# A change to a kernel

A Trainium2 kernel in raw Bass. Each change is traced through the code before it is run; then its result is given, and at the end why.

## The inputs

From the reference program:

~~~python
D_MODEL = 1024
BATCH = 1
SEQ = 512
DEPTH = 1
SSM_WIDTH = D_MODEL // 2
SSM_GROUP = 16
SSM_GROUPS = SSM_WIDTH // SSM_GROUP
SSM_STATE = 64
NSA_HEADS = 8
NSA_KV_GROUPS = 2
HEADS_PER_GROUP = NSA_HEADS // NSA_KV_GROUPS
HEAD_DIM = 64
NSA_WIDTH = NSA_HEADS * HEAD_DIM
CMP_STRIDE = 16
CMP_BLOCK = 2 * CMP_STRIDE
CMP_HIDDEN = 2 * HEAD_DIM
SEL_BLOCK = 64
SEL_TOP_K = 16
WINDOW = 512
Q_BLOCK = 128
D_FF = 4 * D_MODEL
N_MIXERS = 2
KV_WIDTH = 3 * 2 * NSA_KV_GROUPS * HEAD_DIM
IN_WIDTH = SSM_WIDTH + NSA_WIDTH + KV_WIDTH + 3 * NSA_HEADS + N_MIXERS * D_MODEL
EPS = 1e-6
NEG_INF = -1e30
FORCE_BONUS = 1e4
GRID_W = 64
CTX_LEN = 256
D_MIX = D_MODEL
ML_HEADS = 4
ML_HEAD_DIM = 128
ML_WIDTH = ML_HEADS * ML_HEAD_DIM
HG_HEADS = 4
HG_HEAD_DIM = 128
HG_WIDTH = HG_HEADS * HG_HEAD_DIM
ML_COLS = 4 * ML_WIDTH + 4 * ML_HEADS
HG_COLS = 5 * HG_WIDTH
IN_COLS = ML_COLS + HG_COLS
CONV_W = 3
D_FF_2 = 2816
ML_CHUNK = 64
HG_CHUNK = 32
N_MOD = 6
F32 = jnp.float32
def setup_inputs(seed=0):
    out = dict(first_inputs(seed))
    for name, value in second_inputs(seed + 1).items():
        if name != "x":
            out[name + "_2"] = value
    return out
def setup_inputs(seed=0):
    import zlib
    import numpy as np
    out = dict(_drawn_inputs(seed))
    spreads = {}
    factors = {'norm1_g': 6.871,
     'ssm_a_re': 200.0,
     'ssm_a_im': 67.976,
     'ssm_log_dt': 71.592,
     'ssm_b_re': 139.16,
     'ssm_b_im': 132.656,
     'ssm_c_re': 136.72,
     'ssm_c_im': 132.408,
     'ssm_b_glu': 62.05,
     'cmp_pe_k': 8.0,
     'cmp_pe_v': 2.999,
     'q_norm_g': 8.0,
     'k_norm_g': 8.0,
     'norm2_g': 3.147,
     'ctx_2': 5.391,
     'b_mod_2': 2.895,
     'norm1_w_2': 4.337,
     'mlstm_norm_w_2': 56.096,
     'hgrn_lb_logits_2': 24.356,
     'hgrn_norm_w_2': 4.666,
     'c_ctx_2': 4.317,
     'mlstm_conv_w_2': 5.318,
     'norm2_w_2': 8.0}
    for name, (base, spread) in spreads.items():
        noise = np.random.default_rng([zlib.crc32(name.encode()), seed]).standard_normal(out[name].shape)
        drawn = base * np.exp(spread * noise) if base else spread * noise
        out[name] = __import__('jax').numpy.asarray(drawn.astype(out[name].dtype))
    for name, factor in factors.items():
        out[name] = (out[name] * factor).astype(out[name].dtype)
    return out
~~~

## The kernel

This version passes the check below. Parts that the changes do not touch are left out, as marked.

~~~python
import concourse.bass as bass
# ... lines 2 to 7 stand in the diff
AX = mybir.AxisListType
ds = bass.ds
P = 128
T, C, D = 512, 256, 1024
S = C + T
TT, CT, DT = T // P, C // P, D // P
ST = CT + TT
EPS = 1e-6
GROUPS, GROUP, STATE = 32, 16, 64
STEP = P // GROUP
CHUNKS = T // STEP
UT = GROUPS * GROUP // P
HEADS, HD = 8, 64
# ... lines 21 to 24 left out
FF = 4 * D
FT = FF // P
FAR = 2.56e32
MH = 4
FF2 = 2816
F2T = FF2 // P
TAPS = 9
GRID_W, ROWS = 64, 8
# ... lines 33 to 44 left out
VEC0 = VEC["mlstm_conv_w_2"]
# ... lines 46 to 58 stand in the diff
        out[name] = at
        at += n
    return out
T0, C0 = offsets(TILES), offsets(CHUNK_OF)
BANKS, SLOTS = 4, 2
# ... lines 64 to 70 left out
TURN_B = 0.0019350051879882812
# ... lines 72 to 77 stand in the diff
LEVELS = (64, 32, 16, 8, 4, 2, 1)
# ... lines 79 to 81 left out
class Steps:
    def __init__(self, eng, sem):
        self.eng, self.sem, self.base, self.n = eng, sem, 0, 0
# ... lines 85 to 92 left out
    def enter(self, i, steps):
        self.start, self.steps = self.base + self.n, steps
        self.base, self.n = self.start + i * steps, 0
    def leave(self, rounds):
        assert self.n == self.steps, f"{self.n} steps, not {self.steps}"
        self.base, self.n = self.start + rounds * self.steps, 0
def two_block_program(nc, a, out):
    ctx = ExitStack()
# ... lines 101 to 106 stand in the diff
        mean_d = sb("mean_d", [P, P])
# ... lines 108 to 117 left out
        ffn_taps = sb("ffn_taps", [P, TAPS * 2 * F2T])
# ... lines 119 to 122 left out
        wv2 = sb("wv2", [P, HD])
# ... lines 124 to 129 stand in the diff
        rstd = sb("rstd", [P, T])
        root = sb("root", [P, 2, T])
# ... lines 132 to 137 stand in the diff
            for k in shape:
                n *= k
            v = arena[:, at:at + n]
            names = "abcd"[:len(shape)]
            if len(shape) > 1:
                v = v.rearrange(f"p ({' '.join(names)}) -> p {' '.join(names)}",
                                **{k: s for k, s in zip(names[1:], shape[1:])})
            return v
        K = 1024
# ... lines 147 to 163 left out
        AT = 8 * K + GROUPS * (STEP + 1) * GROUP
# ... lines 165 to 176 left out
        AT2 = AT + 12 * K + S5_TERMS * GROUPS + K
# ... lines 178 to 193 left out
        N = AT + 2 * K
# ... lines 195 to 198 left out
        bias = area(N + 7 * K, 2, T)
# ... lines 200 to 207 left out
        y_nsa = area(4 * K, 4, T)
# ... lines 209 to 216 stand in the diff
        ml_k = area(4 * K, MH, S)
# ... lines 218 to 220 left out
        at = 15 * K + MH * SUMS
# ... lines 222 to 239 left out
        at = W2 + CT * T + TT * T // 2 + 2 * TT * P
        y_tok = area(at, TT, P)
        squared = area(at + TT * P, TT, P)
        at = W2 + 6 * S
# ... lines 244 to 256 left out
        h_tok = area(W3 + 4 * T + S, TT, P)
# ... lines 258 to 266 stand in the diff
        def unit_tiles(u):
# ... lines 268 to 275 left out
        banks = [ctx.enter_context(nc.psum_tensor(f"bank{i}", [P, T], F32)) for i in range(8)]
        acc = banks[:BANKS]
# ... lines 278 to 283 left out
        loaded = [sem(f"chunk_loaded{i}") for i in range(SLOTS)]
        chunk_used = sem("chunk_used")
        acc_full = sem("acc_full")
# ... lines 287 to 291 left out
        rstd_ready, h_ready = sem("rstd_ready"), sem("h_ready")
# ... lines 293 to 298 left out
        silu_ready, mod_full, mod_out, mod_in, mod_flipped, mod_ready = (
            sem(n) for n in ("silu_ready", "mod_full", "mod_out", "mod_in", "mod_flipped", "mod_ready"))
        mod_stored = [sem(f"mod_stored{k}") for k in range(2)]
        kv_in, blocks_ready = sem("kv_in"), sem("blocks_ready")
        hid_full, hid_ready, kc_full, kc_sq, kc_mean, kc_ready, vc_full, vc_ready = (
            sem(n) for n in ("hid_full", "hid_ready", "kc_full", "kc_sq", "kc_mean", "kc_ready", "vc_full", "vc_ready"))
        qk_sq, qk_rstd, k_normed, k_dup = (sem(n) for n in ("qk_sq", "qk_rstd", "k_normed", "k_dup"))
# ... lines 306 to 313 stand in the diff
            sem(n) for n in ("g16_ready", "rows_in", "neg_ready", "ln_ready", "rows_ready", "max_out", "cols_ready"))
        lb_logit, lb_sig, lb_ready, same_ready, ones_ready = (
            sem(n) for n in ("lb_logit", "lb_sig", "lb_ready", "same_ready", "ones_ready"))
        z_ctx, z_ready, f_ready, logf_ready, sums_ready, sums_kept = (
            sem(n) for n in ("z_ctx", "z_ready", "f_ready", "logf_ready", "sums_ready", "sums_kept"))
        diff_ready, exp_ready, kq_ready, hg_o, hg_rstd, hg_y, hg_flipped, hg_done = (
            sem(n) for n in ("diff_ready", "exp_ready", "kq_ready", "hg_o", "hg_rstd", "hg_y", "hg_flipped", "hg_done"))
# ... lines 321 to 327 stand in the diff
            return vrows[VEC[name] - at:VEC[name] - at + n, tile, 0:src.shape[1]], src
# ... lines 329 to 337 left out
        for h in range(2):
            half = slice(h * HD, (h + 1) * HD)
# ... lines 340 to 356 left out
        small_loads = [(w_gate[:], a["w_in"][0][:, gate_at:gate_at + 3 * HEADS].rearrange("(k p) n -> p k n", p=P)),
                       (w_mgate[:], a["w_in_2"][0][:, mgate_at:mgate_at + 4 * MH].rearrange("(k p) n -> p k n", p=P)),
# ... lines 359 to 364 stand in the diff
                .rearrange("p (k g n) -> p k g n", k=n, g=KVG)
        block = ctx.enter_context(nc.Block())
        def full(eng, t, more=0):
            eng.wait_ge(acc_full, t + 1 + more)
        def copied(eng, t, more=0):
            eng.wait_ge(acc_out[t % BANKS], t // BANKS + 1 + more)
        def out_of(t, ins):
            ins.then_inc(acc_out[t % BANKS], 1)
        cells = iter(range(2, 24))
        def free(eng, place, n=1):
            cell = tick[:, next(cells)].unsqueeze(1)
            (eng.copy(cell, zero[:]) if eng is nc.scalar else eng.memset(cell, 0.0)).then_inc(place, n)
        def vcol(name, k=0):
# ... lines 378 to 386 stand in the diff
                dst = ring[:, n % SLOTS, 0:DT * width].rearrange("p (k n) -> p k n", n=width)
                src = w[:, at:at + width] if isinstance(at, int) else w[:, ds(at, width)]
                src = src.rearrange("(k p) n -> p k n", p=P)
                half = DT // 2
                load(n, (dst[:, :half], src[:, :half]), (dst[:, half:], src[:, half:]), **kw)
# ... lines 392 to 395 left out
            width = 2 * P
# ... lines 397 to 412 left out
            dst = ring[:, g % SLOTS, :].rearrange("p (k n) -> p k n", k=UT)
            load(g, (dst[:, 0:2], w_glu[:, 0:2]), (dst[:, 2:4], w_glu[:, 2:4]))
            gates_at = gate_at + 3 * HEADS
            with sp.Fori(0, DT) as i:
                for m, w in enumerate((a["w_proj_ssm"], a["w_proj_nsa"])):
                    n = C0["merge"] + m
                    dst = ring[:, n % SLOTS, 0:12 * P].rearrange("p (k n) -> p k n", n=P)
                    load(n, (dst[:, 0:DT], w_in[:, ds(i * P + gates_at + m * D, P)].rearrange("(k p) n -> p k n", p=P)),
                         (dst[:, DT:], w[0][:, ds(i * P, P)].rearrange("(k p) n -> p k n", p=P)), i=i, per=2)
            def whole(name, w, chunks):
                with sp.Fori(0, chunks // 2) as i:
# ... lines 424 to 433 stand in the diff
                for k in range(2):
# ... lines 435 to 445 stand in the diff
            with sp.Fori(0, MH) as i:
                for k in range(2):
                    columns(C0["ml_in"] + k, w_in2, i * P + k * MH * P, P, i=i, per=2)
            with sp.Fori(0, MH) as i:
                for k in range(2):
                    n = C0["ml_o"] + k
                    dst = ring[:, n % SLOTS, 0:DT // 2 * P].rearrange("p (k n) -> p k n", n=P)
# ... lines 453 to 468 stand in the diff
                    copied(sp, T0["final"] + 2 * t + k)
                sp.dma_start(out_v[:, t], out_tok[:, t]).then_inc(stored, 16)
            sp.wait_ge(stored, 16 * TT)
        @block.gpsimd
        def _(pool):
# ... lines 474 to 587 left out
            with pool.Fori(0, MH) as i:
# ... lines 589 to 591 left out
                for n in range(2 * TT):
# ... lines 593 to 595 left out
                    else:
# ... lines 597 to 608 stand in the diff
                if t >= BANKS:
                    pe.wait_ge(acc_out[t % BANKS], t // BANKS + more)
            def arrived(n, more=0):
                pe.wait_ge(loaded[n % SLOTS], 32 * (n // SLOTS + 1) + 32 * more)
            def slot(n, k=DT):
                return ring[:, n % SLOTS, :].rearrange("p (k n) -> p k n", k=k)
# ... lines 615 to 816 left out
            with pe.Fori(0, DT) as i:
                for m in range(2):
# ... lines 819 to 821 left out
                    for j, (at, kt, src) in enumerate(((0, DT, hT), (DT, 4, (y_ssm, y_nsa)[m]))):
                        t = T0["merge"] + 2 * m + j
                        claim(t, i)
                        for k in range(kt):
                            ins = pe.matmul(acc[t % BANKS][:], w[:, at + k, :], src[:, k, :], start=k == 0, stop=k == kt - 1)
                            if j == 0 and k == 0:
                                ins.then_inc(chunk_used, 1)
                        ins.then_inc(acc_full, 1)
            def looped(name, src, rounds):
                with pe.Fori(0, rounds) as i:
                    for k in range(2):
                        linear(T0[name] + 2 * k, C0[name] + k, src, i=i, tile_rounds=1, slot_rounds=1)
# ... lines 834 to 858 stand in the diff
            pe.wait_ge(ctx_in, 16)
# ... lines 860 to 993 left out
            with pe.Fori(0, MH) as i:
# ... lines 995 to 1028 left out
                ins.then_inc(acc_full, 1)
            for b in range(MH * 8 - 4, MH * 8):
                copied(pe, T0["ml"] + b)
# ... lines 1032 to 1065 stand in the diff
                for k in range(2):
                    b = T0["final"] + 2 * t + k
                    claim(b)
                    for c in range(4):
                        ins = flip(acc[b % BANKS][:, c * P:(c + 1) * P], hT[:, 4 * k + c, t * P:(t + 1) * P])
                    ins.then_inc(acc_full, 1)
        @block.scalar
        def _(sc):
# ... lines 1074 to 1195 left out
            with sc.Fori(0, KVG) as gi:
                def exps(n):
# ... lines 1198 to 1203 left out
                    for m in range(2):
                        ins = sc.activation(prob[:, n % 2, m, 0:w], score[:, n % 2, m, 0:w], ACT.Exp,
                                            bias=st[:, 4 + m:5 + m], accum_out=st[:, 7 + m:8 + m])
                    ins.then_inc(prob_ready, 1)
                exps(0)
                for n in range(QUERIES):
# ... lines 1210 to 1214 left out
                        sc.wait_ge(o_full, gi * QUERIES + n - 1)
# ... lines 1216 to 1221 stand in the diff
                  .then_inc(gelu_done, 1)
# ... lines 1223 to 1227 left out
            for m in range(UT):
                t = T0["glu"] + m
                full(sc, t)
                out_of(t, sc.activation(yT[:, m].rearrange("p s j -> p (s j)"), acc[t % BANKS][:], ACT.Sigmoid,
                                        bias=vcol("ssm_b_glu", m)))
            with sc.Fori(0, DT) as i:
                sc.wait_ge(merged_ready, i + 1)
                for m in range(2):
# ... lines 1236 to 1251 stand in the diff
            for c in range(4):
# ... lines 1253 to 1264 left out
            def shifted(dst, shift, col, scaled):
                for c in range(DT):
                    sc.wait_ge(h_scaled, scaled + c + 1)
                    sc.activation(dst[:, c, :], dst[:, c, :], ACT.Identity, bias=mod[:, shift * DT + c, col:col + 1])\
                      .then_inc(h_ready, 1)
# ... lines 1270 to 1402 left out
            with sc.Fori(0, MH) as i:
# ... lines 1404 to 1416 left out
                for b in range(TT):
                    sc.wait_ge(ml_h, TT * i + b + 1)
                    last = step.mark(sc.activation(squared[:, b, :], h_tok[:, b, :], ACT.Square,
                                                   accum_out=stat2[:, 0, TT + b:TT + b + 1]))
                step.wait(last)
# ... lines 1422 to 1444 stand in the diff
            inverse_root(rstd[:], stat[:]).then_inc(rstd_ready, 1)
# ... lines 1446 to 1451 left out
        def _(ve):
            step = Steps(ve, dve_step)
            def product(out, x, y):
                return ve.tensor_tensor(out, x, y, ALU.mult)
# ... lines 1456 to 1490 left out
            def norm(gain, start):
                ve.wait_ge(rstd_ready, start + 1)
                for c in range(DT):
                    ve.scalar_tensor_tensor(hT[:, c, :], xT[:, c, :], vcol(gain, c), rstd[:], ALU.mult, ALU.mult)\
                      .then_inc(h_ready, 1)
# ... lines 1496 to 1727 left out
            def residual(name, rounds, gain=None):
                with ve.Fori(0, rounds) as i:
                    for k in range(4):
                        t = T0[name] + k
                        full(ve, t, 4 * i)
                        x = xT[:, ds(4 * i + k, 1), :].rearrange("p a n -> p (a n)")
                        if gain is None:
                            out_of(t, ve.tensor_tensor(x, acc[t % BANKS][:], x, ALU.add))
                        else:
                            out_of(t, ve.scalar_tensor_tensor(x, acc[t % BANKS][:], mod[:, ds(gain * DT + k + 4 * i, 1), 0],
                                                              x, ALU.mult, ALU.add))
            def residual_done(name):
# ... lines 1740 to 1756 stand in the diff
            ve.wait_ge(lb_sig, 2)
# ... lines 1758 to 1763 left out
            for k, (name, scale, col) in enumerate((("norm1_w_2", 1, 0), ("norm1_w_2", 1, 1), ("norm2_w_2", 4, 0))):
                last = step.mark(ve.scalar_tensor_tensor(amod[:, k], mod[:, scale * DT:(scale + 1) * DT, col], 1.0,
                                                         vec[:, VEC[name]:VEC[name] + DT], ALU.add, ALU.mult))
            step.wait(last)
            def scaled(dst, src, gain, r):
                for c in range(DT):
                    ve.scalar_tensor_tensor(dst[:, c, :], src[:, c, :], amod[:, gain, c:c + 1], r, ALU.mult, ALU.mult)\
                      .then_inc(h_scaled, 1)
# ... lines 1772 to 1904 left out
            with ve.Fori(0, MH) as i:
# ... lines 1906 to 1952 left out
                out_of(t + 7, ve.scalar_tensor_tensor(ml_q[:, ds(i, 1), :], acc[(t + 7) % BANKS][:].unsqueeze(1),
                                                      vec[:, ds(i + VEC["mlstm_norm_w_2"], 1)], o_sig.unsqueeze(1),
                                                      ALU.mult, ALU.mult))
# ... lines 1956 to 1975 stand in the diff
# ... lines 1976 to 1997 left out
~~~

## The check

Each version is built for the chip and then run in the instruction-level simulator with its race detector on. The run must end, and the outputs must be finite and agree with the reference within bounds. A version can fail by a data race, a semaphore race, a deadlock, NaN or inf, wrong values, a read of memory that it has not written, or a refusal by the build. The simulator fills memory that was never written with NaN and refuses most reads of bytes that still belong to an earlier tile.

## Change 1, to the kernel above

~~~diff
--- before.py
+++ after.py
@@ -2,6 +2,7 @@
 from concourse import mybir
 from contextlib import ExitStack
 F32 = mybir.dt.float32
+F32R = mybir.dt.float32r
 U8 = mybir.dt.uint8
 ACT = mybir.ActivationFunctionType
 ALU = mybir.AluOpType
@@ -46,13 +47,13 @@
 VEC1 = VEC["pe"]
 TILES = (("params", 4), ("x", DT), ("u", UT), ("q", 4), ("kernel", 8), ("bt", 8), ("kv", 6), ("gates", 1),
          ("state", 4), ("v_tok", 2), ("qk_norm", 6), ("y", 4), ("o_nsa", 4), ("glu", UT), ("merge", 32),
-         ("out1", DT), ("up1", FT), ("down1", DT),
+         ("out1", DT), ("up1_0", FT // 2), ("down1_0", DT), ("up1_1", FT // 2), ("down1_1", DT),
          ("ctx", 4), ("gate_rows", 2), ("v2", 12), ("gate_cols", 1), ("hg_in", 16), ("hg", 64), ("ml", 32),
-         ("out2", DT), ("up2", 2 * F2T), ("down2", DT), ("final", 8))
+         ("out2", DT), ("up2_0", 24), ("down2_0", DT), ("up2_1", 20), ("down2_1", DT), ("final", 8))
 CHUNK_OF = (("u", 2), ("q", 2), ("kv", 3), ("mod0", 8), ("cmp", 2), ("mod1", 8), ("mod2", 8), ("glu", 1),
             ("merge", 16), ("out1", 4),
-            ("up1", 16), ("down1", 16), ("v2", 4), ("hg_in", 8), ("ml_in", 8),
-            ("ml_o", 8), ("out2", 4), ("up2", F2T), ("down2", 16))
+            ("up1_0", 8), ("down1_0", 8), ("up1_1", 8), ("down1_1", 8), ("v2", 4), ("hg_in", 8), ("ml_in", 8),
+            ("ml_o", 8), ("out2", 4), ("up2_0", 12), ("down2_0", 8), ("up2_1", 10), ("down2_1", 8))
 def offsets(plan):
     at, out = 0, {}
     for name, n in plan:
@@ -72,6 +73,10 @@
 TURN_C = TWO_PI - TURN_A - TURN_B
 ROUND = 12582912.0
 ATT_STEPS = 136
+SPLITS1 = 32
+SPLIT0 = {name: C0[name] - C0["up1_0"] for name in ("up1_0", "down1_0", "up1_1", "down1_1")}
+SPLIT0.update((name, C0[name] - C0["up2_0"] + SPLITS1) for name in ("up2_0", "down2_0", "up2_1", "down2_1"))
+F2_HALF = (12, 10)
 SEGS = (P + 1) * ST
 SUMS = 2 * SEGS + 16
 PRE_F, SUF_B, PRE_B, CTX_F = (2 * SEGS + k for k in (0, 4, 8, 10))
@@ -101,6 +106,9 @@
     with ctx:
         def sb(name, shape, dt=F32):
             return ctx.enter_context(nc.sbuf_tensor(name, shape, dt))
+        def parts(**shapes):
+            with ExitStack() as shared:
+                return [shared.enter_context(nc.sbuf_tensor(name, [P, *shape], F32R)) for name, shape in shapes.items()]
         def sem(name):
             return ctx.enter_context(nc.semaphore(name))
         ident = sb("ident", [P, P])
@@ -124,6 +132,7 @@
         mod = sb("mod", [P, NMOD * DT, 2])
         silu_c = sb("silu_c", [P, DT, 2])
         xT = sb("xT", [P, DT, T])
+        hT_hi, = parts(hT_hi=(DT, T))
         hT = sb("hT", [P, DT, T])
         ring = sb("ring", [P, SLOTS, DT * 2 * P])
         sq = sb("sq", [P, 2, T])
@@ -132,6 +141,8 @@
         tick = sb("tick", [P, 24])
         zero = sb("zero", [P, 1])
         same = sb("same", [P, len(LEVELS), P], U8)
+        act_hi, act_lo, h_lo, w_hi, w_lo = parts(act_hi=(FT // 2, T), act_lo=(FT // 2, T), h_lo=(DT, T),
+                                                 w_hi=(SLOTS, DT * 2 * P), w_lo=(SLOTS, DT * 2 * P))
         arena = sb("arena", [P, ARENA])
         def area(at, *shape):
             n = 1
@@ -209,8 +220,10 @@
         merged = area(N, DT, T)
         sig = area(N + 4 * K, 2, T)
         prod = area(N + 5 * K, 2, 2, T)
-        act = area(0, FT, T)
-        relu = area(AT2, 4, T)
+        h_new = area(8 * K, DT, T)
+        assert FT * T + DT * T + 2 * SLOTS * DT * 2 * P == 28 * K
+        relu = area(28 * K, 2, T)
+        relu2 = root
         ml_q = area(0, MH, T)
         hg_g = area(2 * K, MH, T)
         y_all = area(0, 2 * MH, T)
@@ -258,9 +271,9 @@
         weight = area(W3 + 5 * T + S, 2, ST, T)
         assert W3 + 5 * T + S + 2 * ST * T <= 15 * K + MH * SUMS
         causal = area(W2, 2, P)
-        act2 = area(0, F2T, T)
-        raw = area(11 * K, 4, T)
-        conv = area(13 * K, 4, T)
+        raw = area(28 * K, 4, T)
+        conv = area(30 * K, 4, T)
+        gated = sq
         out_tok = area(0, TT, D)
         sums_v = sums[:, :, 0:2 * SEGS].rearrange("p h (d a n) -> p h d a n", d=2, a=ST)
         ek, eq, eq_b = sq, root, rstd
@@ -306,8 +319,10 @@
         qn_ready, score_full, cscore_full, score_ready, prob_ready, cprob_ready = (
             sem(n) for n in ("qn_ready", "score_full", "cscore_full", "score_ready", "prob_ready", "cprob_ready"))
         pt_full, pt_out, cpt_out, o_full, o_ready = (sem(n) for n in ("pt_full", "pt_out", "cpt_out", "o_full", "o_ready"))
-        merged_ready, x1_ready, relu_ready, act_ready = (
-            sem(n) for n in ("merged_ready", "x1_ready", "relu_ready", "act_ready"))
+        merged_ready, x1_ready, act_hi_ready, act_ready = (
+            sem(n) for n in ("merged_ready", "x1_ready", "act_hi_ready", "act_ready"))
+        h_new_ready, h_hi_ready = sem("h_new_ready"), sem("h_hi_ready")
+        hi_ready, split_ready, split_used = sem("hi_ready"), sem("split_ready"), sem("split_used")
         stored = sem("stored")
         ctx_in, h_scaled = sem("ctx_in"), sem("h_scaled")
         g16_ready, rows_in, neg_ready, ln_ready, rows_ready, max_out, cols_ready = (
@@ -321,7 +336,8 @@
         max_in, qk_conv, qk_ready, gap_ready, w_ready, p_ready, p_masked, ml_o, ml_h, ml_rstd, ml_y = (
             sem(n) for n in ("max_in", "qk_conv", "qk_ready", "gap_ready", "w_ready", "p_ready", "p_masked", "ml_o",
                              "ml_h", "ml_rstd", "ml_y"))
-        conv_ready, silu2_ready, act2_ready = (sem(n) for n in ("conv_ready", "silu2_ready", "act2_ready"))
+        conv_ready, silu2_ready, gated_ready, gated_hi_ready, act2_ready = (
+            sem(n) for n in ("conv_ready", "silu2_ready", "gated_ready", "gated_hi_ready", "act2_ready"))
         out_ready = sem("out_ready")
         def rows(at, name, src, tile=0):
             n = src.shape[0]
@@ -359,6 +375,8 @@
                        (mgate_b[:], a["mlstm_gate_b_2"].rearrange("a n -> n a")),
                        (wk2[:, 0], a["cmp_wk2"][0]), (wk2[:, 1], a["cmp_wk2"][0]), (wv2[:], a["cmp_wv2"][0])]
         CONSTS = 10 + HEADS
+        def value(part):
+            return part.bitcast(F32)
         def block_cols(kind):
             n = CMP_BLOCK // 2
             return blocks[kind][:].rearrange("p a n -> p (a n)")[:, 0:n * KVG * NCMP]\
@@ -378,9 +396,12 @@
             return vec[:, VEC[name] + k:VEC[name] + k + 1]
         @block.sync
         def _(sp):
-            def load(n, *pairs, i=0, per=0):
-                if n >= SLOTS or per:
-                    sp.wait_ge(chunk_used, n - SLOTS + 1 + i * per)
+            skipped = [0]
+            def load(n, *pairs, i=0, per=0, split=None):
+                if split is not None:
+                    sp.wait_ge(split_ready, split + 1 + i * per)
+                elif n >= SLOTS or per:
+                    sp.wait_ge(chunk_used, n - SLOTS + 1 - skipped[0] + i * per)
                 for dst, src in pairs:
                     sp.dma_start(dst, src).then_inc(loaded[n % SLOTS], 16)
             def columns(n, w, at, width, **kw):
@@ -424,10 +445,21 @@
                     for k in range(2):
                         columns(C0[name] + k, w, i * (2 * width) + k * width, width, i=i, per=2)
             whole("out1", a["w_out"][0], 4)
-            whole("up1", a["w_up"][0], 16)
-            with sp.Fori(0, 4) as i:
-                for k in range(4):
-                    columns(C0["down1"] + k, a["w_down"][0][k * D:(k + 1) * D, :], i * width, width, i=i, per=4)
+            for h in range(2):
+                n, q = C0[f"up1_{h}"], SPLIT0[f"up1_{h}"]
+                w = a["w_up"][0][:, h * FF // 2:(h + 1) * FF // 2]
+                if h == 0:
+                    for k in range(2):
+                        columns(n + k, w, k * width, width)
+                with sp.Fori(1 - h, 4) as i:
+                    for k in range(2):
+                        columns(n + k, w, i * (2 * width) + k * width, width, i=i, per=2, split=q + k - 2)
+                n, q = C0[f"down1_{h}"], SPLIT0[f"down1_{h}"]
+                with sp.Fori(0, 2) as i:
+                    for k in range(4):
+                        w = a["w_down"][0][h * FF // 2 + k % 2 * D:h * FF // 2 + (k % 2 + 1) * D, :]
+                        columns(n + k, w, i * (2 * width) + k // 2 * width, width, i=i, per=4, split=q + k - 2)
+            skipped[0] += SPLITS1 - 1
             w_in2 = a["w_in_2"][0]
             hg_at = mgate_at + 4 * MH
             for m, at in enumerate((hg_at + 3 * MH * P, 2 * MH * P)):
@@ -435,11 +467,12 @@
                     n = C0["v2"] + 2 * m + k
                     dst = ring[:, n % SLOTS, :].rearrange("p (k n) -> p k n", k=DT // 2)
                     src = w_in2[k * D // 2:(k + 1) * D // 2, at:at + MH * P].rearrange("(k p) n -> p k n", p=P)
-                    load(n, (dst[:, 0:2], src[:, 0:2]), (dst[:, 2:4], src[:, 2:4]))
-            def pairs(n, w, ats, i, per):
+                    load(n, (dst[:, 0:2], src[:, 0:2]), (dst[:, 2:4], src[:, 2:4]),
+                         split=SPLITS1 - SLOTS + k if m == 0 else None)
+            def pairs(n, w, ats, i, per, split=None):
                 dst = ring[:, n % SLOTS, :].rearrange("p (m k n) -> p m k n", m=2, k=DT)
                 load(n, *[(dst[:, m], w[:, ds(at, P)].rearrange("(k p) n -> p k n", p=P)) for m, at in enumerate(ats)],
-                     i=i, per=per)
+                     i=i, per=per, split=split)
             with sp.Fori(0, MH) as i:
                 for k, (m0, m1) in enumerate(((0, 1), (2, 4))):
                     pairs(C0["hg_in"] + k, w_in2, [i * P + hg_at + m * MH * P for m in (m0, m1)], i, 2)
@@ -453,16 +486,27 @@
                     src = w_in2[k * D // 2:(k + 1) * D // 2, ds(i * P + 3 * MH * P, P)].rearrange("(k p) n -> p k n", p=P)
                     load(n, (dst[:, 0:2], src[:, 0:2]), (dst[:, 2:4], src[:, 2:4]), i=i, per=2)
             whole("out2", a["w_out_2"][0], 4)
-            with sp.Fori(0, F2T // 2) as i:
-                for k in range(2):
-                    pairs(C0["up2"] + k, a["w_up_2"][0], [i * (2 * P) + k * P + m * FF2 for m in range(2)], i, 2)
-            with sp.Fori(0, 2) as i:
-                for k in range(8):
-                    n, kt = C0["down2"] + k, F2T // 2
-                    dst = ring[:, n % SLOTS, 0:kt * P].rearrange("p (k n) -> p k n", n=P)
-                    src = a["w_down_2"][0][k % 2 * kt * P:(k % 2 + 1) * kt * P, ds(i * (4 * P) + k // 2 * P, P)]
-                    src = src.rearrange("(k p) n -> p k n", p=P)
-                    load(n, (dst[:, 0:6], src[:, 0:6]), (dst[:, 6:kt], src[:, 6:kt]), i=i, per=8)
+            for h, width2 in enumerate(F2_HALF):
+                n, q = C0[f"up2_{h}"], SPLIT0[f"up2_{h}"]
+                def up(i, k, **kw):
+                    at = h * F2_HALF[0] * P + k * P
+                    pairs(n + k, a["w_up_2"][0], [i * (2 * P) + at + m * FF2 for m in range(2)], i, 2, **kw)
+                if h == 0:
+                    with sp.Fori(0, 1) as i:
+                        for k in range(2):
+                            up(i, k)
+                with sp.Fori(1 - h, width2 // 2) as i:
+                    for k in range(2):
+                        up(i, k, split=q + k - 2)
+                n, q = C0[f"down2_{h}"], SPLIT0[f"down2_{h}"]
+                rows2 = slice(h * F2_HALF[0] * P, (h * F2_HALF[0] + width2) * P)
+                with sp.Fori(0, 2) as i:
+                    for k in range(4):
+                        dst = ring[:, (n + k) % SLOTS, 0:width2 * P].rearrange("p (k n) -> p k n", n=P)
+                        src = a["w_down_2"][0][rows2, ds(i * (4 * P) + k * P, P)].rearrange("(k p) n -> p k n", p=P)
+                        half = width2 // 2
+                        load(n + k, (dst[:, :half], src[:, :half]), (dst[:, half:], src[:, half:]), i=i, per=4,
+                             split=q + k - 2)
             out_v = out[0].rearrange("(t p) c -> p t c", p=P)
             for t in range(TT):
                 for k in range(2):
@@ -597,12 +641,48 @@
                         copied(pool, T0["ml"] + 1 + CT + b, 2 * i)
                     w = weight[:, d, CT + b, b * P:(b + 1) * P]
                     pool.tensor_tensor(w, w, causal[:, d], ALU.mult).then_inc(p_masked, 1)
-            free(pool, act2_ready, 2)
-            with pool.Fori(0, F2T // 2) as i:
-                for j in range(2):
-                    pool.wait_ge(silu2_ready, 2 * i + j + 1)
-                    pool.tensor_tensor(act2[:, ds(2 * i + j, 1), :], conv[:, 2 * j].unsqueeze(1),
-                                       conv[:, 2 * j + 1].unsqueeze(1), ALU.mult).then_inc(act2_ready, 1)
+            def low(n, q, more=0):
+                pool.wait_ge(hi_ready, q + 1 + more)
+                pool.tensor_tensor(w_lo[:, n % SLOTS, :], ring[:, n % SLOTS, :], value(w_hi[:, n % SLOTS, :]), ALU.subtract)\
+                    .then_inc(split_ready, 1)
+            for k in range(2):
+                low(C0["up2_0"] + k, SPLITS1 + k)
+            for h, width2 in enumerate(F2_HALF):
+                n, q = C0[f"up2_{h}"], SPLIT0[f"up2_{h}"]
+                done = h * F2_HALF[0]
+                def gate(i, j):
+                    pool.wait_ge(silu2_ready, done + 2 * i + j + 1)
+                    pool.tensor_tensor(gated[:, j], conv[:, 2 * j], conv[:, 2 * j + 1], ALU.mult).then_inc(gated_ready, 1)
+                def gated_low(i, j):
+                    pool.wait_ge(gated_hi_ready, done + 2 * i + j + 1)
+                    pool.tensor_tensor(act_lo[:, ds(2 * i + j, 1), :], gated[:, j].unsqueeze(1),
+                                       value(act_hi[:, ds(2 * i + j, 1), :]), ALU.subtract).then_inc(act2_ready, 1)
+                def round_(i, first):
+                    low(n + 2, q + 2, 2 * i)
+                    if not first:
+                        gated_low(i - 1, 0)
+                        gate(i - 1, 1)
+                    low(n + 3, q + 3, 2 * i)
+                    if not first:
+                        gated_low(i - 1, 1)
+                    gate(i, 0)
+                last = width2 // 2 - 1
+                with pool.Fori(0, 1) as i:
+                    round_(i, True)
+                with pool.Fori(1, last + 1) as i:
+                    round_(i, False)
+                with pool.Fori(last, last + 1) as i:
+                    gated_low(i, 0)
+                    gate(i, 1)
+                    gated_low(i, 1)
+                n, q = C0[f"down2_{h}"], SPLIT0[f"down2_{h}"]
+                if h == 0:
+                    with pool.Fori(0, 2) as i:
+                        for k in range(2, 6):
+                            low(n + k, q + k, 4 * i)
+                else:
+                    for k in range(2, 8):
+                        low(n + k, q + k)
         @block.tensor
         def _(pe):
             def claim(t, more=0):
@@ -834,25 +914,38 @@
             pe.wait_ge(merged_ready, DT + 1)
             looped("out1", merged, 2)
             mean_square(DT + 6, DT, T)
-            pe.wait_ge(h_ready, 2 * DT)
-            looped("up1", hT, 8)
-            pe.wait_ge(act_ready, FT + 4)
-            with pe.Fori(0, 2) as i:
-                for mp in range(2):
+            def product(out, w, x, n, more, q, start, stop):
+                for k, cols in w:
+                    for m, (u, v) in enumerate(((w_hi, x[0]), (w_hi, x[1]), (w_lo, x[0]))):
+                        ins = pe.matmul(out, u[:, n % SLOTS, cols], v[:, k, :],
+                                        start=start and k == w[0][0] and m == 0, stop=stop and k == w[-1][0] and m == 2)
+                        if q and k == w[0][0] and m == 0:
+                            ins.then_inc(split_used, 1)
+                return ins
+            for h in range(2):
+                n, q, t = C0[f"up1_{h}"], SPLIT0[f"up1_{h}"], T0[f"up1_{h}"]
+                with pe.Fori(0, 4) as i:
+                    for c in range(2):
+                        pe.wait_ge(split_ready, q + c + 1 + 2 * i)
+                        for m in range(2):
+                            b = t + 2 * c + m
+                            claim(b, i)
+                            if h == 0 and c == 0 and m == 0:
+                                pe.wait_ge(h_ready, 2 * DT)
+                            w = [(k, slice((2 * k + m) * P, (2 * k + m + 1) * P)) for k in range(DT)]
+                            product(acc[b % BANKS][:], w, (hT_hi, h_lo), n + c, i, m == 0, True, True).then_inc(acc_full, 1)
+                n, q, t = C0[f"down1_{h}"], SPLIT0[f"down1_{h}"], T0[f"down1_{h}"]
+                pe.wait_ge(act_ready, 2 + (h + 1) * FT // 2)
+                with pe.Fori(0, 2) as i:
                     for c in range(4):
-                        n = C0["down1"] + 4 * mp + c
-                        arrived(n, 4 * i)
-                        w = slot(n)
+                        pe.wait_ge(split_ready, q + c + 1 + 4 * i)
                         for m in range(2):
-                            t = T0["down1"] + 2 * mp + m
-                            if c == 0:
-                                claim(t, i)
-                            for k in range(DT):
-                                ins = pe.matmul(acc[t % BANKS][:], w[:, k, m * P:(m + 1) * P], act[:, c * DT + k, :],
-                                                start=c == 0 and k == 0, stop=c == 3 and k == DT - 1)
-                                if m == 0 and k == 0:
-                                    ins.then_inc(chunk_used, 1)
-                            if c == 3:
+                            b = t + c // 2 * 2 + m
+                            if c % 2 == 0:
+                                claim(b, i)
+                            w = [(k + c % 2 * DT, slice((2 * k + m) * P, (2 * k + m + 1) * P)) for k in range(DT)]
+                            ins = product(acc[b % BANKS][:], w, (act_hi, act_lo), n + c, i, m == 0, c % 2 == 0, c % 2 == 1)
+                            if c % 2:
                                 ins.then_inc(acc_full, 1)
             pe.wait_ge(mod_in, 16)
             flip(mod_banks[0][:, 0:2 * NMOD * DT], mod_back[0:2 * NMOD * DT], 2 * NMOD * DT).then_inc(mod_flipped, 1)
@@ -1032,34 +1125,24 @@
             looped("out2", y_all, 2)
             mean_square(norms + 2 * DT, 4 * DT, T)
             pe.wait_ge(h_ready, 5 * DT)
-            with pe.Fori(0, F2T // 2) as i:
-                for j in range(2):
-                    n = C0["up2"] + j
-                    arrived(n, i)
-                    w = ring[:, n % SLOTS, :].rearrange("p (m k n) -> p m k n", m=2, k=DT)
-                    for m in range(2):
-                        t = T0["up2"] + 2 * j + m
-                        claim(t, i)
-                        for k in range(DT):
-                            ins = pe.matmul(acc[t % BANKS][:], w[:, m, k, :], hT[:, k, :], start=k == 0, stop=k == DT - 1)
-                            if m == 0 and k == 0:
-                                ins.then_inc(chunk_used, 1)
-                        ins.then_inc(acc_full, 1)
-            pe.wait_ge(act2_ready, F2T + 2)
-            with pe.Fori(0, 2) as i:
-                for m in range(4):
-                    t = T0["down2"] + m
-                    claim(t, i)
+            for h, width2 in enumerate(F2_HALF):
+                n, q, t = C0[f"up2_{h}"], SPLIT0[f"up2_{h}"], T0[f"up2_{h}"]
+                with pe.Fori(0, width2 // 2) as i:
                     for c in range(2):
-                        n, kt = C0["down2"] + 2 * m + c, F2T // 2
-                        arrived(n, 4 * i)
-                        w = ring[:, n % SLOTS, 0:kt * P].rearrange("p (k n) -> p k n", n=P)
-                        for k in range(kt):
-                            ins = pe.matmul(acc[t % BANKS][:], w[:, k, :], act2[:, c * kt + k, :],
-                                            start=c == 0 and k == 0, stop=c == 1 and k == kt - 1)
-                            if k == 0:
-                                ins.then_inc(chunk_used, 1)
-                    ins.then_inc(acc_full, 1)
+                        pe.wait_ge(split_ready, q + c + 1 + 2 * i)
+                        for m in range(2):
+                            b = t + 2 * c + m
+                            claim(b, i)
+                            w = [(k, slice((m * DT + k) * P, (m * DT + k + 1) * P)) for k in range(DT)]
+                            product(acc[b % BANKS][:], w, (hT_hi, h_lo), n + c, i, m == 0, True, True).then_inc(acc_full, 1)
+                n, q, t = C0[f"down2_{h}"], SPLIT0[f"down2_{h}"], T0[f"down2_{h}"]
+                pe.wait_ge(act2_ready, h * F2_HALF[0] + width2)
+                with pe.Fori(0, 2) as i:
+                    for c in range(4):
+                        pe.wait_ge(split_ready, q + c + 1 + 4 * i)
+                        claim(t + c, i)
+                        w = [(k, slice(k * P, (k + 1) * P)) for k in range(width2)]
+                        product(acc[(t + c) % BANKS][:], w, (act_hi, act_lo), n + c, i, True, True, True).then_inc(acc_full, 1)
             mean_square(norms + 3 * DT, 5 * DT, T)
             pe.wait_ge(out_ready, DT)
             for t in range(TT):
@@ -1216,6 +1299,8 @@
                     sc.copy(cprobT[0:NCMP, n % 2, :], banks[3][0:NCMP, 0:P])
                     sc.copy(probT[:, n % 2, 1, 0:w], banks[6][:, 0:w]).then_inc(pt_out, 1)
                 sc.wait_ge(o_full, gi * QUERIES + QUERIES)
+            for k in range(2):
+                sc.wait_ge(mod_stored[k], 16 + 16 * 12)
             for m in range(UT):
                 sc.wait_ge(y_sum, m + 1)
                 sc.activation(gelu_y[:, m, :].rearrange("p (j s) -> p s j", s=STEP), yT[:, m], ACT.Gelu_apprx_tanh)\
@@ -1236,16 +1321,41 @@
                     t = T0["merge"] + 2 * m
                     full(sc, t, 4 * i)
                     out_of(t, sc.activation(sig[:, m, :], acc[t % BANKS][:], ACT.Sigmoid))
+            def high(n, q, more=0, slots=0, free=False):
+                sc.wait_ge(loaded[n % SLOTS], 32 * (n // SLOTS + 1) + 32 * slots)
+                if not free:
+                    sc.wait_ge(split_used, q + more)
+                sc.copy(w_hi[:, n % SLOTS, :], ring[:, n % SLOTS, :]).then_inc(hi_ready, 1)
+            sc.wait_ge(merged_ready, DT + 1)
+            high(C0["up1_0"], 0, free=True)
             sc.wait_ge(x1_ready, 1)
             squares(xT, T, DT)
             sc.wait_ge(sq_used, 2 * DT)
             inverse_root(rstd[:], stat[:]).then_inc(rstd_ready, 1)
-            with sc.Fori(0, FT // 4) as i:
-                sc.wait_ge(act_ready, 4 * i + 4)
-                for k in range(4):
-                    t = T0["up1"] + k
-                    full(sc, t, 4 * i)
-                    out_of(t, sc.activation(relu[:, k, :], acc[t % BANKS][:], ACT.Relu))
+            for c in range(DT):
+                sc.wait_ge(h_new_ready, c + 1)
+                sc.copy(hT_hi[:, c, :], h_new[:, c, :]).then_inc(h_hi_ready, 1)
+            high(C0["up1_0"] + 1, 1, free=True)
+            for h in range(2):
+                n, q, t = C0[f"up1_{h}"], SPLIT0[f"up1_{h}"], T0[f"up1_{h}"]
+                with sc.Fori(0, 4) as i:
+                    for k in range(4):
+                        full(sc, t + k, 4 * i)
+                        sc.wait_ge(act_ready, 4 * i + FT // 2 * h + k + 1)
+                        out_of(t + k, sc.activation(relu[:, k % 2, :], acc[(t + k) % BANKS][:], ACT.Relu))
+                        copied(sc, t + k, i)
+                        sc.activation(act_hi[:, ds(4 * i + k, 1), :], relu[:, k % 2, :].unsqueeze(1), ACT.Square)\
+                          .then_inc(act_hi_ready, 1)
+                        if k % 2:
+                            high(n + 2 + k // 2, q + 2 + k // 2, 2 * i, i, free=True)
+                n, q = C0[f"down1_{h}"], SPLIT0[f"down1_{h}"]
+                if h == 0:
+                    with sc.Fori(0, 2) as i:
+                        for k in range(2, 6):
+                            high(n + k, q + k, 4 * i, 2 * i)
+                else:
+                    for k in range(2, 8):
+                        high(n + k, q + k)
             sc.wait_ge(lb_logit, 1)
             sc.activation(lb[:, 0], lb[:, 2], ACT.Sigmoid, scale=-1.0).then_inc(lb_sig, 1)
             sc.activation(lb[:, 1], lb[:, 2], ACT.Sigmoid).then_inc(lb_sig, 1)
@@ -1422,23 +1532,64 @@
                 step(sc.activation(stat2[:, 1, TT:], stat2[:, 0, TT:], ACT.Ln, scale=1.0 / P, bias=eps[:]))
                 sc.activation(stat2[:, 2, TT:], stat2[:, 1, TT:], ACT.Exp, scale=-0.5).then_inc(ml_rstd, 1)
                 step.leave(MH)
+            full(sc, T0["out2"])
+            high(C0["up2_0"], SPLITS1, free=True)
             sc.wait_ge(x1_ready, 3)
             squares(xT, T, 4 * DT)
             sc.wait_ge(sq_used, 5 * DT)
             inverse_root(rstd[:], stat[:]).then_inc(rstd_ready, 1)
-            shifted(hT, 3, 0, 2 * DT)
-            with sc.Fori(0, F2T // 2) as i:
-                sc.wait_ge(act2_ready, 2 * i + 2)
-                for k in range(4):
-                    t = T0["up2"] + k
-                    full(sc, t, 4 * i)
-                    sc.wait_ge(conv_ready, 4 * i + k + 1)
-                    sc.copy(raw[:, k], acc[t % BANKS][:])
-                    centre = ffn_taps[:, ds(i * 2 + TAPS // 2 * 2 * F2T + k % 2 * F2T + k // 2, 1)]
-                    out_of(t, sc.mul(conv[:, k], acc[t % BANKS][:], centre))
-                for j in range(2):
-                    sc.wait_ge(conv_ready, 4 * i + 4 + 2 * j + 2)
+            high(C0["up2_0"] + 1, SPLITS1 + 1, free=True)
+            for c in range(DT):
+                sc.wait_ge(h_scaled, 2 * DT + c + 1)
+                step(sc.activation(h_new[:, c, :], h_new[:, c, :], ACT.Identity, bias=mod[:, 3 * DT + c, 0:1]))
+                sc.copy(hT_hi[:, c, :], h_new[:, c, :]).then_inc(h_hi_ready, 1)
+            for h, width2 in enumerate(F2_HALF):
+                n, q, t = C0[f"up2_{h}"], SPLIT0[f"up2_{h}"], T0[f"up2_{h}"]
+                done = h * F2_HALF[0]
+                def copies(i, j, later):
+                    for k in (2 * j, 2 * j + 1):
+                        b = t + k
+                        full(sc, b, 4 * i)
+                        sc.wait_ge(conv_ready, 2 * done + 4 * i + k + 1)
+                        sc.copy(raw[:, k], acc[b % BANKS][:])
+                        if later:
+                            sc.wait_ge(gated_ready, done + 2 * i + j - 1)
+                        centre = TAPS // 2 * 2 * F2T + k % 2 * F2T + j + done
+                        out_of(b, sc.mul(conv[:, k], acc[b % BANKS][:], ffn_taps[:, ds(i * 2 + centre, 1)]))
+                def silu(i, j):
+                    sc.wait_ge(conv_ready, 4 + 2 * done + 4 * i + 2 * j + 2)
                     sc.activation(conv[:, 2 * j], conv[:, 2 * j], ACT.Silu).then_inc(silu2_ready, 1)
+                def gated_high(i, j):
+                    sc.wait_ge(gated_ready, done + 2 * i + j + 1)
+                    sc.copy(act_hi[:, ds(2 * i + j, 1), :], gated[:, j].unsqueeze(1)).then_inc(gated_hi_ready, 1)
+                def round_(i, first):
+                    copies(i, 0, h or not first)
+                    high(n + 2, q + 2, 2 * i, i, free=True)
+                    if not first:
+                        gated_high(i - 1, 0)
+                        silu(i - 1, 1)
+                    copies(i, 1, h or not first)
+                    high(n + 3, q + 3, 2 * i, i, free=True)
+                    if not first:
+                        gated_high(i - 1, 1)
+                    silu(i, 0)
+                last = width2 // 2 - 1
+                with sc.Fori(0, 1) as i:
+                    round_(i, True)
+                with sc.Fori(1, last + 1) as i:
+                    round_(i, False)
+                with sc.Fori(last, last + 1) as i:
+                    gated_high(i, 0)
+                    silu(i, 1)
+                    gated_high(i, 1)
+                n, q = C0[f"down2_{h}"], SPLIT0[f"down2_{h}"]
+                if h == 0:
+                    with sc.Fori(0, 2) as i:
+                        for k in range(2, 6):
+                            high(n + k, q + k, 4 * i, 2 * i)
+                else:
+                    for k in range(2, 8):
+                        high(n + k, q + k)
             sc.wait_ge(x1_ready, 4)
             squares(xT, T, 5 * DT)
             sc.wait_ge(sq_used, 6 * DT)
@@ -1740,17 +1891,58 @@
                 for k in range(BANKS):
                     copied(ve, T0[name] + DT - BANKS + k)
                 ve.memset(tick[:, 1:2], 0.0).then_inc(x1_ready, 1)
+            def low(n, q, more=0):
+                ve.wait_ge(hi_ready, q + 1 + more)
+                ve.tensor_tensor(w_lo[:, n % SLOTS, :], ring[:, n % SLOTS, :], value(w_hi[:, n % SLOTS, :]), ALU.subtract)\
+                  .then_inc(split_ready, 1)
             residual("out1", 2)
             residual_done("out1")
-            norm("norm2_g", 1)
-            free(ve, act_ready, 4)
-            with ve.Fori(0, FT // 4) as i:
-                for k in range(4):
-                    copied(ve, T0["up1"] + k, i)
-                    r = relu[:, k, :].unsqueeze(1)
-                    product(act[:, ds(4 * i + k, 1), :], r, r).then_inc(act_ready, 1)
-            residual("down1", 2)
-            residual_done("down1")
+            free(ve, chunk_used)
+            low(C0["up1_0"], 0)
+            ve.wait_ge(rstd_ready, 2)
+            for c in range(DT):
+                ve.scalar_tensor_tensor(h_new[:, c, :], xT[:, c, :], vcol("norm2_g", c), rstd[:], ALU.mult, ALU.mult)\
+                  .then_inc(h_new_ready, 1)
+            for c in range(DT):
+                ve.wait_ge(h_hi_ready, c + 1)
+                ve.tensor_tensor(h_lo[:, c, :], h_new[:, c, :], value(hT_hi[:, c, :]), ALU.subtract).then_inc(h_ready, 1)
+            low(C0["up1_0"] + 1, 1)
+            free(ve, act_ready, 2)
+            for h in range(2):
+                n, q, t = C0[f"up1_{h}"], SPLIT0[f"up1_{h}"], T0[f"up1_{h}"]
+                with ve.Fori(0, 4) as i:
+                    step.enter(i, 4)
+                    for k in range(4):
+                        copied(ve, t + k, i)
+                        step(product(relu2[:, k % 2, :], relu[:, k % 2, :], relu[:, k % 2, :]))
+                        ve.wait_ge(act_hi_ready, FT // 2 * h + 4 * i + k + 1)
+                        ve.tensor_tensor(act_lo[:, ds(4 * i + k, 1), :], relu2[:, k % 2, :].unsqueeze(1),
+                                         value(act_hi[:, ds(4 * i + k, 1), :]), ALU.subtract).then_inc(act_ready, 1)
+                        if k % 2:
+                            low(n + 2 + k // 2, q + 2 + k // 2, 2 * i)
+                    step.leave(4)
+                n, q, t = C0[f"down1_{h}"], SPLIT0[f"down1_{h}"], T0[f"down1_{h}"]
+                def round_(i, splits):
+                    for m in range(2):
+                        for k in range(2 * m, 2 * m + 2):
+                            if k + 2 < splits:
+                                low(n + 2 + k, q + 2 + k, 4 * i)
+                        for k in range(2 * m, 2 * m + 2):
+                            full(ve, t + k, 4 * i)
+                            x = xT[:, ds(4 * i + k, 1), :]
+                            out_of(t + k, ve.tensor_tensor(x, acc[(t + k) % BANKS][:].unsqueeze(1), x, ALU.add))
+                if h == 0:
+                    with ve.Fori(0, 2) as i:
+                        round_(i, 8)
+                else:
+                    with ve.Fori(0, 1) as i:
+                        round_(i, 8)
+                    with ve.Fori(1, 2) as i:
+                        round_(i, 4)
+                if h == 0:
+                    for k in range(BANKS):
+                        copied(ve, t + DT - BANKS + k)
+            residual_done("down1_1")
             logits = vec[:, VEC["hgrn_lb_logits_2"]:VEC["hgrn_lb_logits_2"] + 4 * MH]\
                 .rearrange("p (d l h) -> p d l h", d=2, l=2)
             ve.tensor_tensor(lb[:, 2], logits[:, :, 1], logits[:, :, 0], ALU.subtract).then_inc(lb_logit, 1)
@@ -1956,20 +2148,30 @@
                 step.leave(MH)
             residual("out2", 2, 2)
             residual_done("out2")
+            free(ve, chunk_used)
             ve.wait_ge(rstd_ready, 5)
-            scaled(hT, xT, 2, rstd[:])
+            scaled(h_new, xT, 2, rstd[:])
+            for c in range(DT):
+                ve.wait_ge(h_hi_ready, DT + c + 1)
+                ve.tensor_tensor(h_lo[:, c, :], h_new[:, c, :], value(hT_hi[:, c, :]), ALU.subtract).then_inc(h_ready, 1)
             free(ve, conv_ready, 4)
-            with ve.Fori(0, F2T // 2) as i:
-                step.enter(i, 4 * (TAPS - 2))
-                for j in range(2):
-                    for m in range(2):
-                        copied(ve, T0["up2"] + 2 * j + m, i)
-                    convolve([(conv[:, 2 * j + m], raw[:, 2 * j + m], ROWS,
-                               lambda k, m=m: ffn_taps[:, ds(i * 2 + k * 2 * F2T + m * F2T + j, 1)], 0) for m in range(2)],
-                             conv_ready)
-                step.leave(F2T // 2)
-            residual("down2", 2, 5)
-            residual_done("down2")
+            for h, width2 in enumerate(F2_HALF):
+                t = T0[f"up2_{h}"]
+                with ve.Fori(0, width2 // 2) as i:
+                    step.enter(i, 4 * (TAPS - 2))
+                    for j in range(2):
+                        for m in range(2):
+                            copied(ve, t + 2 * j + m, i)
+                        at = [m * F2T + h * F2_HALF[0] + j for m in range(2)]
+                        convolve([(conv[:, 2 * j + m], raw[:, 2 * j + m], ROWS,
+                                   lambda k, m=m: ffn_taps[:, ds(i * 2 + k * 2 * F2T + at[m], 1)], 0) for m in range(2)],
+                                 conv_ready)
+                    step.leave(width2 // 2)
+                residual(f"down2_{h}", 2, 5)
+                if h == 0:
+                    for k in range(BANKS):
+                        copied(ve, T0["down2_0"] + DT - BANKS + k)
+            residual_done("down2_1")
             ve.wait_ge(rstd_ready, 6)
             for c in range(DT):
                 ve.scalar_tensor_tensor(hT[:, c, :], xT[:, c, :], vcol("final_norm_w_2", c), rstd[:], ALU.mult, ALU.mult)\
~~~

### Trace

1. Hunks in order.
 - `F32R` is added.
 - `TILES`/`CHUNK_OF` split up1/down1 and up2/down2 into halves.
 - `SPLIT0`, `SPLITS1`, `F2_HALF` are added.
 - `parts` allocates F32R tensors and leaves their scope; `hT_hi` precedes `hT`, and five parts precede `arena`.
 - `h_new`, `relu`, `relu2`, `raw`, `conv`, `gated` are placed anew.
 - New semaphores: `act_hi_ready`, `h_new_ready`, `h_hi_ready`, `hi_ready`, `split_ready`, `split_used`, `gated_ready`, `gated_hi_ready`.
 - Sync: loads can wait on `split_ready`, with `skipped`.
 - Pool: `low`, `gate`, `gated_low`.
 - Tensor: three-term `product`.
 - Scalar: a `mod_stored` wait, `high`, the relu/Square loop, gated rounds.
 - Vector: `low`, `h_lo`, `act_lo`, `round_`, `free(ve, chunk_used)` twice.

2. Indices. C0: out1 50, up1_0 54, down1_0 62, up1_1 70, down1_1 78, v2 86 (as before), out2 114, up2_0 118, down2_0 130, up2_1 138, down2_1 148. SPLIT0: 0, 8, 16, 24; 32, 44, 52, 62, ending at 70. T0: up1_0 107, down1_0 123, up1_1 131, down1_1 147, ctx 155. The ctx tile was 147, so later tiles keep their bank modulo 4. up2_0 is 294, down2_0 318, up2_1 326, down2_1 346.

3. Does leaving the ExitStack in `parts` lose the storage? The list is built before the scope ends, then the bytes are released. `hT` has `hT_hi`'s size and comes next; the five parts sum to 8K+8K+4K+4K+4K = 28K words, which the assert also states (16K+4K+8K). They alias `arena` from word 0: act_hi 0, act_lo 8K, h_lo 16K, w_hi 20K, w_lo 24K. `relu` at 28K and `raw`/`conv` at 28K..32K lie above. `ARENA` is left out, so its reach to 32K words cannot be summed. The aliasing is intended.

4. Ring reuse at entry. `load(54)` waits for `chunk_used` 53 and `load(55)` for 54. The printed merge code increments at a chunk's first matmul. If that counted from chunk 0, load n could overwrite chunk n-2 in use, so the count must start one chunk late; the start is left out. Chunks 1..53 then give 53, and `free(ve, chunk_used)` after `residual_done("out1")` gives 54. Chunk 88 waits for 88-2+1-31 = 56, which is 54 plus the two increments of 86 and 87. Chunk 119 waits for 119-1-31 = 87: 54+32, plus the second `free`. Consistent.

5. Ring reuse inside. up1_0, i=1, k=0 waits `split_ready` ≥ 0+0-2+1+2 = 1, so chunk 0 is split. Last trip i=3, k=1 waits 6, chunk 5. down1_0 k=0 waits 7. v2 waits 31 and 32. `low` increments after `hi_ready`, so both readers of the slot are done.

6. Can `w_hi` be overwritten while the array reads it? In up, `high(..., free=True)` follows `full` of tiles 2i·2 and +1, so chunk 2i is finished. Elsewhere `split_used >= q+more` means chunk q-1's first matmul completed; matmuls complete in program order by the Trainium skill's TensorE page, so chunk q-2 is done. `product` increments for `m == 0` only, once per chunk. `w_lo` follows through `hi_ready`. Closed.

7. Split counts. up1_0 takes 2 before the loop and chunks 2..9 in it; down1_0 `k in range(2, 6)`, i=0,1 takes 10..17; up1_1 takes 18..25; down1_1 k=2..7 takes 26..31. Total 32. Vector's `round_(i, 8)` gives four, `round_(i, 4)` two: 8, then 4+2. These match. `loaded` targets rise by 32 per slot per pair, as `slots=i` and `2*i` say.

8. Deadlock at the end of down1_0? Vector's low for local chunk 9 needs `split_used` 17, the first matmul of up1_1. Its claim is tile 131, bank 3, last held by tile 127, down1_0 trip 1, k=0. Vector has drained that before this low. No cycle.

9. Relu ring. Tile j waits `act_ready` ≥ j+1; with the two free increments that is tile j-2 finished. Square waits `copied` for its own Relu. Vector waits for `step` on `relu2` and for `act_hi_ready` before `act_lo`. Four steps a trip match `enter(i, 4)`. The tensor wait `2 + 16(h+1)` matches. In half 1 act_hi is rewritten only after a tile of up1_1 is full, hence after down1_0.

10. h. `h_new` (8K..12K) overlaps act_lo's head. Vector writes it, scalar copies it, vector subtracts after `h_hi_ready`, and only then come act_lo writes. `merged` at N = 12800+2048 = 14848 to 18944 overlaps h_lo, but residual out1 shows those matmuls over. The early `high(54)` writes 20480..22528 and meets `prod` (19968..22016), closed by `merged_ready, DT + 1`. `mod_stored` waits guard other staging; its increments, the place of `mod_back` and the ctx load are left out and cannot be judged.

11. Second FFN. `conv_ready` ≥ 2done+4i+k+1 with four free gives tile g-4. `later` demands `gated_ready` ≥ done+2i+j-1, the previous use of that conv pair; at h=1, i=0, j=0 that is 11, pair 10. Scalar round i: copies 0, high, gated_high(i-1,0), silu(i-1,1), copies 1 (needs gate(i-1,1)), high, gated_high(i-1,1), silu(i,0). Pool: low, gated_low(i-1,0), gate(i-1,1), low, gated_low(i-1,1), gate(i,0). Each need precedes its wait. The tail trips at 5 and 4 finish the pairs; `act2_ready` reaches 12 and 22.

12. Is Pool's read of `gated` after its own write stale? `gated_low` waits on `gated_hi_ready`, itself after `gated_ready`, and each core keeps its own partitions. Closed.

13. Phase 2 h: `h_scaled` 2·DT+c+1, `step` between the in-place bias and the copy, `h_hi_ready` DT+c+1, `h_ready` 5·DT. Taps column `i*2 + k*2*F2T + m*F2T + 12h + j` matches `centre`. Layout `(m*DT+k)*P` matches `pairs`; down2 rows 0..1536 and 1536..2816 fit widths 12 and 10. For the narrower chunk `high` reads stale but written ring words; no matmul uses them.

14. Numbers and operands. hi·hi, hi·lo and lo·hi are summed, omitting only lo·lo. All F32R matmul operands are written as F32R by copy, Square or subtract, in SBUF. Pool touches no PSUM. `free` takes one net more tick cell of 22; the other uses are left out.

15. Weighing: no fault is found in the printed lines. The riskiest new access is the early write of `w_hi` in the arena, closed by `sc.wait_ge(merged_ready, DT + 1)`. Remaining risk lies in unseen occupants of words 16K..28K. The forecast is a pass.

Verdict before the run: it passes the check (chance of passing: 71 in 100).

### Result

The version passed the check.

## Why change 1 passed

A near version read memory that it had not written, or went out of bounds:

~~~text
RuntimeError: Attempt to read data for sbuf tensor arena (id: 41) accessed memory that's potentially conflicting with
  - w_hi (line 111, 
~~~

From that version to this one (the hunks that bear on the fault; one other is left out):

~~~diff
--- before.py
+++ after.py
@@ -221,7 +221,5 @@
         sig = area(N + 4 * K, 2, T)
         prod = area(N + 5 * K, 2, 2, T)
-        act_high = area(0, FT // 2, T)
         h_new = area(8 * K, DT, T)
-        w_high = area(FT * T + DT * T, SLOTS, DT * 2 * P)
         assert FT * T + DT * T + 2 * SLOTS * DT * 2 * P == 28 * K
         relu = area(28 * K, 2, T)
@@ -378,4 +376,6 @@
                        (wk2[:, 0], a["cmp_wk2"][0]), (wk2[:, 1], a["cmp_wk2"][0]), (wv2[:], a["cmp_wv2"][0])]
         CONSTS = 10 + HEADS
+        def value(part):
+            return part.bitcast(F32)
         def block_cols(kind):
             n = CMP_BLOCK // 2
@@ -644,5 +644,5 @@
             def low(n, q, more=0):
                 pool.wait_ge(hi_ready, q + 1 + more)
-                pool.tensor_tensor(w_lo[:, n % SLOTS, :], ring[:, n % SLOTS, :], w_high[:, n % SLOTS, :], ALU.subtract)\
+                pool.tensor_tensor(w_lo[:, n % SLOTS, :], ring[:, n % SLOTS, :], value(w_hi[:, n % SLOTS, :]), ALU.subtract)\
                     .then_inc(split_ready, 1)
             for k in range(2):
@@ -657,5 +657,5 @@
                     pool.wait_ge(gated_hi_ready, done + 2 * i + j + 1)
                     pool.tensor_tensor(act_lo[:, ds(2 * i + j, 1), :], gated[:, j].unsqueeze(1),
-                                       act_high[:, ds(2 * i + j, 1), :], ALU.subtract).then_inc(act2_ready, 1)
+                                       value(act_hi[:, ds(2 * i + j, 1), :]), ALU.subtract).then_inc(act2_ready, 1)
                 def round_(i, first):
                     low(n + 2, q + 2, 2 * i)
@@ -1894,5 +1894,5 @@
             def low(n, q, more=0):
                 ve.wait_ge(hi_ready, q + 1 + more)
-                ve.tensor_tensor(w_lo[:, n % SLOTS, :], ring[:, n % SLOTS, :], w_high[:, n % SLOTS, :], ALU.subtract)\
+                ve.tensor_tensor(w_lo[:, n % SLOTS, :], ring[:, n % SLOTS, :], value(w_hi[:, n % SLOTS, :]), ALU.subtract)\
                   .then_inc(split_ready, 1)
             residual("out1", 2)
@@ -1906,5 +1906,5 @@
             for c in range(DT):
                 ve.wait_ge(h_hi_ready, c + 1)
-                ve.tensor_tensor(h_lo[:, c, :], h_new[:, c, :], hT[:, c, :], ALU.subtract).then_inc(h_ready, 1)
+                ve.tensor_tensor(h_lo[:, c, :], h_new[:, c, :], value(hT_hi[:, c, :]), ALU.subtract).then_inc(h_ready, 1)
             low(C0["up1_0"] + 1, 1)
             free(ve, act_ready, 2)
@@ -1918,5 +1918,5 @@
                         ve.wait_ge(act_hi_ready, FT // 2 * h + 4 * i + k + 1)
                         ve.tensor_tensor(act_lo[:, ds(4 * i + k, 1), :], relu2[:, k % 2, :].unsqueeze(1),
-                                         act_high[:, ds(4 * i + k, 1), :], ALU.subtract).then_inc(act_ready, 1)
+                                         value(act_hi[:, ds(4 * i + k, 1), :]), ALU.subtract).then_inc(act_ready, 1)
                         if k % 2:
                             low(n + 2 + k // 2, q + 2 + k // 2, 2 * i)
@@ -2154,5 +2154,5 @@
             for c in range(DT):
                 ve.wait_ge(h_hi_ready, DT + c + 1)
-                ve.tensor_tensor(h_lo[:, c, :], h_new[:, c, :], hT[:, c, :], ALU.subtract).then_inc(h_ready, 1)
+                ve.tensor_tensor(h_lo[:, c, :], h_new[:, c, :], value(hT_hi[:, c, :]), ALU.subtract).then_inc(h_ready, 1)
             free(ve, conv_ready, 4)
             for h, width2 in enumerate(F2_HALF):
~~~

The split adds F32R tensors whose bytes also belong to others: `parts` leaves its `ExitStack`, so `hT_hi` shares bytes with `hT`, and `act_hi, act_lo, h_lo, w_hi, w_lo` share them with `arena`. ScalarE writes the high parts under their F32R names. The subtractions must read them as F32 under the same names, and `return part.bitcast(F32)` in `value` does that without changing the owner.

The near version declared second views, `w_high = area(FT * T + DT * T, SLOTS, DT * 2 * P)` and `act_high = area(0, FT // 2, T)`. Its `low` read `w_high`, that is, tensor `arena`, at word 20480, where `w_hi` had just been written. The message says so: a read for `arena` conflicts with `w_hi`. The first such read in program order is likely VectorE's `low(C0["up1_0"], 0)`; the message names no instruction. `act_high`, and `hT` read for `hT_hi`, break the same rule and were changed too (not run separately). The rule comes from the message and the check's text: for most reads, bytes must be read under the tensor that last wrote them.

Order over the shared bytes also holds, for example `sc.wait_ge(merged_ready, DT + 1)` before the first `w_hi` write over `prod`. In the second FFN, `gated_ready` and `gated_hi_ready` guard the reuse of `conv` and `gated`, and `split_used` guards that of `w_hi` in the down chunks.

On a chip. No chip run of this version is shown, and a pass in the simulator leaves that open.

The trace in hindsight. The forecast was right. Steps 4 to 11 decided it by closing ring, slot, semaphore and alias order. Steps 3 and 14 stop short of the most breakable point: aliasing is noted and F32R writers are checked, but `value(...)`, which keeps each F32 read under the writer's name, is never traced, and step 15 names another access as riskiest. Step 4 inferred the late start of `chunk_used`, whose lines are left out; step 3 could not form `ARENA`, step 10 left the `mod_stored` increments open, and step 14 the other tick cells. The pass settles these doubts for the simulator, along with step 15's unseen occupants of 16K..28K.

To carry over. When tensors are allocated over bytes of another tensor to hold a second dtype, check for every read that it goes through the name that last wrote those bytes, with a bitcast where the dtype differs, not through an equal-address view of the other tensor.
